# Transformer block mixing a gated delta-rule recurrence, softmax attention and feed-forward

A Trainium2 kernel in Tile, and a series of changes to it. Each change is traced through the code, then its result is given.

The kernel normalises `x`, projects it with split-precision matmuls (`mm3`) and runs a chunked recurrence in `rwkv_group(0)` and `rwkv_group(1)`, three head pairs and eight chunks each. Projection GEMMs listed in `SEQ` (`r`, `k`, `v`, `G`, `Q`, `K`, `V`) serve as filler work on the TensorEngine beside the recurrence; their results stay in SBUF or are spilled to DRAM tiles such as `d_v` and `d_gate`. Windowed softmax attention, gating, an output projection and a feed-forward layer follow. Tiles come from pools with few slots per tag (`hi` 2, `raw` 3, PSUM `mm` 3, `b` 2, `c` 2), and tracked reads and writes order all engines. In addition `join()` adds schedule-only edges that make matmuls recorded in `joined` wait for one step of a filler GEMM named in `JOINTS`.

## The inputs

The reference program's inputs, by name, type and shape:

~~~text
x: float32 [1, 512, 1024]
c: float32 [1, 1024]
w_ada: float32 [1, 1024, 6144]
b_ada: float32 [1, 6144]
g_pre_mix: float32 [1, 1024]
g_post_mix: float32 [1, 1024]
w_in: float32 [1, 1024, 6912]
mu_shift: float32 [1, 2560]
w0: float32 [1, 768]
w2: float32 [1, 64, 768]
a0: float32 [1, 768]
a2: float32 [1, 64, 768]
g2: float32 [1, 128, 768]
k_k: float32 [1, 768]
k_a: float32 [1, 768]
r_k: float32 [1, 12, 64]
lnx_w: float32 [1, 768]
lnx_b: float32 [1, 768]
w_a: float32 [1, 768, 1024]
w_b: float32 [1, 256, 1024]
w_out: float32 [1, 1024, 1024]
g_pre_ffn: float32 [1, 1024]
g_post_ffn: float32 [1, 1024]
w_ffn_in: float32 [1, 1024, 5632]
w_ffn_out: float32 [1, 2816, 1024]
~~~

## The kernel

This version passes the check below. Parts that the changes do not touch are left out, as marked.

~~~python
import math
from contextlib import ExitStack
import numpy as np
import concourse.bass as bass
import concourse.tile as tile
from concourse import mybir
from concourse._compat import with_exitstack
F32 = mybir.dt.float32
F32R = mybir.dt.float32r
AF = mybir.ActivationFunctionType
ALU = mybir.AluOpType
AX = mybir.AxisListType
PSUM = bass.MemoryType.PSUM
DRAM = bass.MemoryType.DRAM
P = 128
D = 1024
S = 512
KT = D // P
NTT = S // P
HD = 64
NPAIR = 6
GP = 3
NCH = 8
C = 64
DFF = 2816
NF = DFF // P
KAPPA = math.exp(-0.5)
NEG = -1.0e30
EPS = 1e-6
GN_EPS = 64e-5
V_MU = 0
V_W0, V_A0, V_KK, V_KA, V_RK, V_LW, V_LB = (20 + 6 * i for i in range(7))
V_BADA = 62
V_GM = 110
V_GF = 118
V_PM = 126
V_PF = 134
NV = 142
C_ID = 0
C_BO = 128
C_MS = 256
C_MI = 320
NC1 = 384
A_COS = 0
A_SIN = 512
# ... lines 46 to 49 left out
W_RK = 0
W_ATT = 14
W_GATE = 32
W_B = 48
W_OUT = 50
W_FI = 58
W_FO = W_FI + 2 * NF
NW = W_FO + NF
RK_ORDER = [(a, p) for p in range(6) for a in "vrk" if not (a == "k" and p < 3) and (a, p) != ("r", 0)]
PRI = 1665
AWB = 6
APRI = 6681
XE = [0, 0]
BT = ["bcbccbbcyb", "bcbbbccbyc"]
WT = "bcbcbcbc"
GT = "yc"
SEQ = ["K5 Q2 r2 A1 A1 v0 v2 r1 A1 N0 v1",
       "G1 G2 G4 k5 G5 G3 G7 k3 k4 G6 N1 A1 A1 G8 A1 v3 A1 A1 r3 A1 v4 A1 A1 G0 A1 A1 K3 A1 A1 Q4 A1 r5 A1 r4 v5 G13",
       "V5 V1 V0 V4 V2 K0 V3 Q0 K2 A1 A1 K4 A1 A1 Q1 A1 K1 A1 Q3 A1 Q5",
       "G9 G10 G11 G12 G15 G14"]
JOINTS = [("lora0", "v2", 5), ("gram01", "G4", 6), ("gram02", "k5", 7), ("inv0", "G8", 3),
          ("gram10", "v5", 4), ("inv1", "K0", 1)]
@with_exitstack
def block_kernel(ctx, tc, x, vec, cst, cst2, cst3, crow, ada, win0, lora, wts, wa, out):
    nc = tc.nc
    V, A, G = nc.vector, nc.scalar, nc.gpsimd
    const = ctx.enter_context(tc.tile_pool(name="const", bufs=1))
    wp = ctx.enter_context(tc.tile_pool(name="wp", bufs=2))
    pp = ctx.enter_context(tc.tile_pool(name="pp", bufs=1, space=PSUM))
    NB = {"mm": 3, "b": 2, "c": 2, "y": 1}
    dp = ctx.enter_context(tc.tile_pool(name="dp", bufs=1, space=DRAM))
    cnt = [0]
    def nm(s):
        cnt[0] += 1
        return f"{s}_{cnt[0]}"
    def bank(tag="b"):
        return pp.tile([P, 512], F32, tag=tag, name=nm("ps"), bufs=NB[tag])
    def r32(ap):
        return ap.bitcast(F32)
    def mm(o, l, r, start, stop):
        i = nc.tensor.matmul(o, l, r, start=start, stop=stop)
        if joint[0] is not None:
            joined.setdefault(joint[0], []).append(i)
        return i
    joint, joined, steps = [None], {}, {}
    def ins_of(i):
        return i.ins if hasattr(i, "ins") else i
    def join():
        for name, item, k in JOINTS:
            if name in joined and item in steps:
                for i in joined.pop(name):
                    tc.add_manual_dep(ins_of(i), ins_of(steps[item][k]).name,
                                      mybir.DependencyInfo(mybir.DependencyClass.NoSync, mybir.DependencyReason.DATA), reason="joint")
    def split(hi, lo, src):
        A.copy(hi, src)
        V.tensor_tensor(out=lo, in0=src, in1=r32(hi), op=ALU.subtract)
    def weights(i, pool=None, src=None, n=1024, bufs=None):
        with tc.high_priority():
            raw = wp.tile([P, 1024], F32, tag="raw", name=nm("raw"), bufs=3)[:, 0:n]
            nc.sync.dma_start(raw, wts[i] if src is None else src)
            if pool is None:
                hi = wp.tile([P, 1024], F32R, tag="hi", name=nm("hi"))[:, 0:n]
                lo = wp.tile([P, 1024], F32R, tag="lo", name=nm("lo"))[:, 0:n]
            else:
                hi = pool.tile([P, 1024], F32R, tag="hx", name=nm("hx"), bufs=bufs)
                lo = pool.tile([P, 1024], F32R, tag="lx", name=nm("lx"), bufs=bufs)
            split(hi, lo, raw)
        return hi, lo
    def mm3(o, wh, wl, ah, al, start, stop):
        mm(o, wh, ah, start, False)
        mm(o, wh, al, False, False)
        return mm(o, wl, ah, False, stop)
    vc = const.tile([P, NV], F32, name="vc")
    cs1 = const.tile([P, NC1], F32, name="cs1")
    small = const.tile([P, 64], F32, name="small")
    ident = cs1[:, C_ID:C_ID + P]
    blockones = cs1[:, C_BO:C_BO + P]
    m_gram = cs1[:, C_MS:C_MS + 2 * C]
    scanmask = const.tile([P, 520], mybir.dt.bfloat16, name="scanmask")
# ... lines 129 to 134 left out
    omu = const.tile([P, 20], F32, name="omu")
    oka = const.tile([P, 6], F32, name="oka")
    silur = const.tile([P, D], F32, name="silur")
    modv = const.tile([P, 48], F32, name="modv")
    modf = const.tile([P, 16], F32, name="modf")
    const.tile([P, 40], F32, name="pad_l")
    rpad = ctx.enter_context(tc.tile_pool(name="rpad", bufs=1, side="right"))
    rpad.tile([P, 120], F32, name="pad_r")
    def vcol(base, i):
        return vc[:, base + i:base + i + 1]
    def rstd_of(pool, ss, n, width, eps):
        t = pool.tile([P, width], F32, tag="rstd", name=nm("rstd"), bufs=2)
        A.activation(t, ss, AF.Sqrt, scale=1.0 / n, bias=eps)
        V.reciprocal(t, t)
        return t
    def ada_col(pool, tag, bufs, i, eng):
        aw = pool.tile([P, D], F32, tag=tag, name=nm("aw"), bufs=bufs)
        eng.dma_start(aw, ada[i])
        V.scalar_tensor_tensor(out=aw, in0=aw, scalar=1.0, in1=silur, op0=ALU.mult, op1=ALU.mult, accum_out=modv[:, i:i + 1])
    def ada_comb(q, gbase, comb, banks):
        cols = slice(8 * q, 8 * q + 8)
        V.tensor_tensor(out=modv[:, cols], in0=modv[:, cols], in1=vc[:, V_BADA + 8 * q:V_BADA + 8 * q + 8], op=ALU.add)
        V.tensor_tensor(out=modv[:, cols], in0=modv[:, cols], in1=vc[:, gbase:gbase + 8], op=ALU.mult)
        ps = bank(banks)
        nc.tensor.transpose(ps[0:8, 0:P], modv[:, cols], ident)
        A.copy(comb[0:8, 0:P], ps[0:8, 0:P])
        row = dp.tile([8, P], F32, name=f"row{q}")
        G.dma_start(row, comb[0:8, 0:P])
        G.dma_start(comb, row.rearrange("a b -> (a b)")[None, :].to_broadcast([P, D]))
    lo64, hi64 = slice(0, 64), slice(64, 128)
    d_gate = [dp.tile([P, S], F32, name=f"d_gate{i}") for i in range(16)]
    d_z = [dp.tile([P, S], F32, name=f"d_z{i}") for i in range(6)]
    d_q, d_k, d_v = ([[dp.tile([P, S], F32, name=f"d_{n}{g}{i}") for i in range(2)] for g in range(3)] for n in "qkv")
    phA = ExitStack()
    hp_ = phA.enter_context(tc.tile_pool(name="hp", bufs=1))
    hh = hp_.tile([P, KT, S], F32R, name="hh")
    hl = hp_.tile([P, KT, S], F32R, name="hl")
    gp = phA.enter_context(tc.tile_pool(name="gp", bufs=1))
    phR = ExitStack()
    lp = phR.enter_context(tc.tile_pool(name="lp", bufs=1))
    cs2 = lp.tile([P, NC2], F32, name="cs2")
    lw_h = lp.tile([P, S], F32R, name="lw_h")
    la_h = lp.tile([P, S], F32R, name="la_h")
    lw_l = lp.tile([P, S], F32R, name="lw_l")
    lg_h = lp.tile([P, S], F32R, name="lg_h")
    lg_l = lp.tile([P, S], F32R, name="lg_l")
    def tmp(tag="t", bufs=9):
        pool = gp if tag == "tg" else lp
        return pool.tile([P, S], F32, tag=tag, name=nm("t"), bufs=bufs)
    def shift_evac(ps, ci, dst):
        A.activation(dst, ps, AF.Copy, scale=omu[:, ci:ci + 1])
        V.scalar_tensor_tensor(out=dst[:, 1:S], in0=ps[:, 0:S - 1], scalar=vcol(V_MU, ci), in1=dst[:, 1:S], op0=ALU.mult, op1=ALU.add)
    def gemm_in(i, item=None):
        wh, wl = weights(i)
        ps = bank("mm")
        steps[item] = []
        for k in range(KT):
            w = slice(k * P, (k + 1) * P)
            steps[item].append(mm3(ps, wh[:, w], wl[:, w], hh[:, k, :], hl[:, k, :], k == 0, k == KT - 1))
        return ps
    def perm_view(t):
        return t.rearrange("p (r l) -> p l r", r=4)
    def nat_view(t):
        return t.rearrange("p (l r) -> p l r", r=4)
    def spill_qk(ps, g, hp, dst):
        sh = tmp("tg", 3)[:, 0:S]
        V.stream_shuffle(sh, ps, [i ^ 16 for i in range(32)])
        t1 = tmp("tg", 3)[:, 0:S]
        V.tensor_tensor(out=t1, in0=ps, in1=cs2[:, A_COS:A_COS + S], op=ALU.mult)
        V.tensor_tensor(out=sh, in0=sh, in1=cs2[:, A_SIN:A_SIN + S], op=ALU.mult)
        if g == 0:
            V.tensor_tensor(out=t1, in0=t1, in1=sh, op=ALU.add)
            G.dma_start(dst, t1)
        else:
            o = tmp("tg", 3)[:, 0:S]
            V.tensor_tensor(out=perm_view(o), in0=nat_view(t1), in1=nat_view(sh), op=ALU.add)
            G.dma_start(dst, o)
    pend = []
    ada_next = [16]
    def flush():
        while pend:
            pend.pop(0)()
    def spill_v(ps, g, dst):
        vt = tmp("tg", 3)[:, 0:S]
        A.copy(vt, ps)
        def rest():
            pt = bank("mm")
            for t in range(NTT):
                src = vt[:, t * P:(t + 1) * P] if g == 0 else vt.rearrange("p (l r) -> p r l", r=4)[:, t, :]
                nc.tensor.transpose(pt[:, t * P:(t + 1) * P], src, ident)
            o = tmp("tg", 3)[:, 0:S]
            A.copy(o, pt)
            G.dma_start(dst, o)
        pend.append(rest)
    def filler(i, item):
        ps = gemm_in(i, item)
        flush()
        return ps
    rkv = {}
    with ExitStack() as ph0:
        p0 = ph0.enter_context(tc.tile_pool(name="p0", bufs=1))
        xt = [p0.tile([P, D], F32, name=f"x{i}") for i in range(NTT)]
        ones = p0.tile([1, P], F32, name="ones")
        V.memset(ones, 1.0)
        cr = p0.tile([1, D], F32, name="cr")
# ... lines 240 to 242 left out
        for h in range(2):
            ps = bank()
            mm(ps, ones, cr[:, h * 512:(h + 1) * 512], True, True)
            (A.copy if h else V.tensor_copy)(silur[:, h * 512:(h + 1) * 512], ps)
        nc.scalar.dma_start(vc, vec)
        nc.scalar.dma_start(cs1, cst)
        ss = p0.tile([P, 4], F32, name="ss")
        for i in range(NTT):
            nc.sync.dma_start(xt[i], x[i * P:(i + 1) * P, :])
        rss = []
        for i in range(NTT):
            junk = p0.tile([P, D], F32, tag="junk", name=nm("junk"), bufs=2)
# ... lines 255 to 265 left out
        bp1 = p0.tile([P, 8], F32, name="bp1")
        V.tensor_scalar(out=bp1, in0=vc[:, V_BADA + 8:V_BADA + 16], scalar1=1.0, scalar2=None, op0=ALU.add)
        acc6 = [bank(t) for t in ("mm", "mm", "mm", "c", "c", "y")]
        xT = p0.tile([P, KT, S], F32, name="xT")
        def xpose(j):
            pt = bank()
            for i in range(NTT):
                nc.tensor.transpose(pt[:, i * P:(i + 1) * P], xt[i][:, j * P:(j + 1) * P], ident)
            A.copy(xT[:, j, :], pt)
        def stage(j):
            hi = wp.tile([P, 1024], F32R, tag="hi", name=nm("hi"))[:, 0:768]
            lo = wp.tile([P, 1024], F32R, tag="lo", name=nm("lo"))[:, 0:768]
            for q in ((1, 0) if j == 0 else (0, 1)):
                ada_col(p0, "aw", AWB, 8 * q + j, nc.sync)
            raw = wp.tile([P, 1024], F32, tag="raw", name=nm("raw"), bufs=3)[:, 0:768]
# ... lines 281 to 286 left out
            md = p0.tile([P, 2], F32, tag="md", name=nm("md"), bufs=2)
# ... lines 288 to 295 left out
            hf = p0.tile([P, S], F32, tag="hf", name=nm("hf"), bufs=2)
# ... lines 297 to 316 left out
        for rows, dst in ((lo64, lw_h), (hi64, la_h)):
            A.copy(dst[rows], t[rows])
            V.tensor_tensor(out=lw_l[rows], in0=t[rows], in1=r32(dst[rows]), op=ALU.subtract)
        V.tensor_copy(lw_h[hi64], r32(lw_h[lo64]))
        A.copy(la_h[lo64], r32(la_h[hi64]))
        t = tmp("tg", 3)[:, 0:S]
        shift_evac(acc6[1], 19, t)
        A.activation(t, t, AF.Sigmoid)
        split(lg_h, lg_l, t)
        for p in range(GP):
            rkv["k", p] = tmp()[:, 0:S]
            shift_evac(acc6[2 + p], 6 + p, rkv["k", p])
        rkv["r", 0] = tmp()[:, 0:S]
        shift_evac(acc6[5], 0, rkv["r", 0])
    rp = phR.enter_context(tc.tile_pool(name="rp", bufs=1))
    def rkv_tile(kind, pi):
        ci = {"r": 0, "k": 6, "v": 12}[kind] + pi
        ps = gemm_in(W_RK + RK_ORDER.index((kind, pi)), f"{kind}{pi}")
        rkv[kind, pi] = tmp()[:, 0:S]
        shift_evac(ps, ci, rkv[kind, pi])
    rnts = {}
    def key_norm(gi):
        ssq = lp.tile([P, GP, 8], F32, tag="ssq", name=nm("ssq"), bufs=2)
        for p in range(GP):
            pi = gi * GP + p
            k0 = rkv["k", pi]
            sq = tmp("tg", 3)[:, 0:S]
            A.activation(sq, k0, AF.Square, scale=vcol(V_KK, pi))
            pss = bank(BT[gi][0])
            for t in range(NTT):
                mm(pss[:, 2 * t:2 * t + 2], sq[:, t * P:(t + 1) * P], blockones[:, 0:P:64], True, True)
            V.tensor_scalar(out=ssq[:, p, :], in0=pss[:, 0:8], scalar1=1e-24, scalar2=None, op0=ALU.max)
        rnt = lp.tile([P, GP, 8], F32, tag="rnt", name=nm("rnt"), bufs=2)
        A.activation(rnt, ssq, AF.Sqrt)
        V.reciprocal(rnt, rnt)
        rnts[gi] = rnt
    def rwkv_group(gi):
        p0i = gi * GP
        raw = wp.tile([P, 1024], F32, tag="raw", name=nm("raw"), bufs=3)
        nc.sync.dma_start(raw[:, 0:384], lora[gi][:, 0:384])
        uw = lp.tile([P, 384], F32R, tag="uw", name=nm("uw"))
        ua = lp.tile([P, 384], F32R, tag="ua", name=nm("ua"))
        split(uw[lo64], uw[hi64], raw[lo64, 0:384])
        split(ua[hi64], ua[lo64], raw[hi64, 0:384])
        rnt = rnts[gi]
        Sg = [None] * GP
        AR = [None] * GP
        BN = [None] * GP
        bonus = [None] * GP
        UV = rp.tile([P, NCH, 2, GP, HD], F32, tag="UV", name=nm("UV"))
        G.memset(UV[0:64, 0], 0.0)
        dg = rp.tile([P, 32], F32, tag="dg", name=nm("dg"))[:, 0:(NCH - 1) * GP].rearrange("p (c a) -> p c a", a=GP)
        xg = rp.tile([P, 32, 32], F32, tag="yb", name=nm("xg"))
        G.memset(xg[:, :, GP * NCH:32], 0.0)
        scr = []
        for p in range(GP):
            pi = p0i + p
            cols = slice(p * P, (p + 1) * P)
            sgm = rp.tile([P, 2, NCH, 2 * C], F32, tag="Sg", name=nm("Sg"), bufs=3)
            Sg[p] = sgm
            scr.append(sgm.rearrange("p e c t -> p (e c t)"))
            joint[0] = f"lora{gi}"
            ps = bank(BT[gi][1])
            mm(ps, uw[:, cols], lw_h, True, False)
            mm(ps, uw[lo64, cols], lw_l[lo64], False, True)
            sg = scr[p][:, 0:520]
            sgv = sg.rearrange("p (c t) -> p c t", t=65)
            G.memset(sgv[:, :, 0:1], 0.0)
            A.activation(sgv[:, :, 1:65], ps.rearrange("p (c t) -> p c t", t=64), AF.Sigmoid, bias=vcol(V_W0, pi))
            ps = bank(BT[gi][2])
            mm(ps, ua[:, cols], la_h, True, False)
            mm(ps, ua[hi64, cols], lw_l[hi64], False, True)
            joint[0] = None
            A.activation(scr[p][:, 1040:1552], ps, AF.Sigmoid, bias=vcol(V_A0, pi))
        for p in range(GP):
            v = rkv["v", p0i + p]
            pt = bank(BT[gi][5])
            for t in range(NTT):
                nc.tensor.transpose(pt[:, t * P:(t + 1) * P], v[:, t * P:(t + 1) * P], ident)
            ptv = pt.rearrange("p (i e w) -> p i e w", i=NTT, e=2)
            for par in range(2):
                A.copy(UV[64:128, par::2, :, p, :], ptv[64 * par:64 * par + 64])
        for p in range(GP):
            pi = p0i + p
            sg, ep, a = scr[p][:, 0:520], scr[p][:, 520:1040], scr[p][:, 1040:1552]
            sgv = sg.rearrange("p (c t) -> p c t", t=65)
            V.tensor_tensor_scan(out=sg, data0=scanmask, data1=sg, initial=0.0, op0=ALU.mult, op1=ALU.add)
            mid = rp.tile([P, NCH], F32, tag="mid", name=nm("mid"), bufs=2)
            V.tensor_copy(mid, sgv[:, :, 32])
            V.tensor_tensor(out=sgv, in0=sgv, in1=mid[:, :, None].to_broadcast([P, NCH, 65]), op=ALU.subtract)
            dt_ = rp.tile([P, NCH - 1], F32, tag="dt", name=nm("dt"), bufs=2)
# ... lines 408 to 413 left out
            emv = em.rearrange("p (c t) -> p c t", t=65)[:, :, 1:65]
            k0 = rkv["k", pi]
            r, v = rkv["r", pi], rkv["v", pi]
            def ch(t):
                return t.rearrange("p (c t) -> p c t", t=64)
            ar = rp.tile([P, NCH, 2 * C], F32, tag="AR", name=nm("AR"), bufs=3)
            bk = rp.tile([P, NCH, 2 * C], F32, tag="BK", name=nm("BK"), bufs=3)
            AR[p] = ar
            prn = bank(BT[gi][3])
            rx = bk.rearrange("p c t -> p (c t)")[:, 0:S]
            A.copy(rx.rearrange("p (a v) -> p a v", v=HD), rnt[:, p, :, None].to_broadcast([P, 8, HD]))
            for t in range(NTT):
                nc.tensor.transpose(prn[:, t * P:(t + 1) * P], rx[:, t * P:(t + 1) * P], ident)
            kk = ar[:, :, C:2 * C]
            V.scalar_tensor_tensor(out=kk, in0=ch(k0), scalar=vcol(V_KK, pi), in1=ch(prn), op0=ALU.mult, op1=ALU.mult)
            V.tensor_tensor(out=ar[:, :, 0:C], in0=kk, in1=epv[:, :, 0:64], op=ALU.mult)
            V.tensor_tensor(out=kk, in0=kk, in1=ch(a), op=ALU.mult)
            V.tensor_tensor(out=bk[:, :, 0:C], in0=kk, in1=emv, op=ALU.mult)
            A.activation(a, a, AF.Identity, scale=vcol(V_KA, pi), bias=oka[:, pi:pi + 1])
            V.tensor_tensor(out=a, in0=a, in1=k0, op=ALU.mult)
            V.tensor_tensor(out=bk[:, :, C:2 * C], in0=ch(a), in1=emv, op=ALU.mult)
            V.tensor_tensor(out=ar[:, :, C:2 * C], in0=ch(r), in1=epv[:, :, 1:65], op=ALU.mult)
            V.scalar_tensor_tensor(out=r, in0=r, scalar=vcol(V_RK, pi), in1=a, op0=ALU.mult, op1=ALU.mult)
            sgm = Sg[p]
            joint[0] = f"gram{gi}{p}"
            for c0 in (0, 4):
                pgr = [bank(BT[gi][6]), bank(BT[gi][7])]
                for c in range(c0, c0 + 4):
                    for e in range(2):
                        rows = slice(64 * e, 64 * e + 64)
                        mm(pgr[e][:, (c - c0) * P:(c - c0 + 1) * P], bk[rows, c, :], ar[rows, c, :], True, True)
                for e in range(2):
                    V.tensor_tensor(out=sgm[:, e, c0:c0 + 4, :], in0=pgr[e].rearrange("p (c t) -> p c t", c=4),
                                    in1=m_gram[:, None, :].to_broadcast([P, 4, 2 * C]), op=ALU.mult)
            joint[0] = None
            for e in range(2):
                for b in range(2):
                    A.copy(xg[64 * e + 32 * b:64 * e + 32 * b + 32, :, p * NCH:(p + 1) * NCH],
                           sgm[32 * b:32 * b + 32, e, :, 32 * b:32 * b + 32].rearrange("p c t -> p t c"))
            BN[p] = bk
            for c0 in (0, 4):
                pt = bank(BT[gi][8 + c0 // 4])
                for c in range(4):
                    nc.tensor.transpose(pt[:, c * P:(c + 1) * P], bk[:, c0 + c, :], ident)
                A.copy(bk[:, c0:c0 + 4, :], pt.rearrange("p (c w) -> p c w", c=4))
        for p in range(GP):
            r, v = rkv["r", p0i + p], rkv["v", p0i + p]
            pbn = bank(BT[gi][4])
            mm(pbn, blockones, r, True, True)
            bo = rp.tile([P, S], F32, tag="bonus", name=nm("bonus"), bufs=3)
            V.tensor_tensor(out=bo, in0=v, in1=pbn, op=ALU.mult)
            bonus[p] = bo
        fU = rp.tile([P, 32, 32], F32, tag="N", name=nm("fU"))
        fT = rp.tile([P, 32, 32], F32, tag="fT", name=nm("fT"))
        fP = rp.tile([P, 384], F32, tag="tn", name=nm("fP"), bufs=2)
        V.transpose(fU, xg)
        G.memset(fT, 0.0)
        G.memset(fT.rearrange("p a b -> p (a b)")[:, 0:1024:33], 1.0)
        for t in range(31):
            n, m = 31 - t, t + 1
            cuts = [(0, n)] if n < 4 else [(0, n // 2), (n // 2, n)]
            prod = [fP[:, a * m:b * m].rearrange("p (a i) -> p a i", a=b - a) for a, b in cuts]
            for (a, b), pv in zip(cuts, prod):
# ... lines 477 to 481 left out
        t1a = rp.tile([32, 2, 32, 32], F32, tag="yb", name=nm("T1"))
        N = rp.tile([P, C, 32], F32, tag="N", name=nm("N"))
# ... lines 484 to 489 left out
        Qd = rp.tile([P, 2, NCH, 64], F32, tag="fT", name=nm("Qd"))
        G.memset(Qd[:, 0], 0.0)
        G.memset(Qd[:, 1], 0.0)
        for p in range(GP):
            pq = bank("c")
            joint[0] = f"inv{gi}" if p == 0 else None
            for c in range(NCH):
                for e in range(2):
                    mm(pq[64 * e + 32:64 * e + 64, c * 32:(c + 1) * 32], Sg[p][0:32, e, c, 32:64], t1a[:, e, :, p * NCH + c], True, True)
            joint[0] = None
            qs = Qd[:, p % 2]
            pqv = pq[:, 0:256].rearrange("p (c t) -> p c t", c=NCH)
            A.copy(qs[32:64, :, 0:32], pqv[32:64])
            V.tensor_copy(qs[96:128, :, 32:64], pqv[96:128])
            for e in range(2):
                (A.copy, V.tensor_copy)[XE[e]](Sg[p][0:64, e, :, 0:C], AR[p][64 * e:64 * e + 64, :, 0:C])
            pn = bank("c")
            for c in range(NCH):
                mm(pn[0:64, c * 32:(c + 1) * 32], qs[:, c, :], N[:, 32:64, p * NCH + c], True, True)
            pnv = pn[:, 0:256].rearrange("p (c t) -> p t c", c=NCH)
            A.copy(N[0:32, 32:64, p * NCH:(p + 1) * NCH], pnv[0:32])
            V.tensor_copy(N[64:96, 32:64, p * NCH:(p + 1) * NCH], pnv[32:64])
        yb = rp.tile([P, GP, NTT, 2, HD], F32, tag="yb", name=nm("yb"))
        st = rp.tile([P, NTT, GP, 2], F32, tag="st", name=nm("st"))
        vr = rp.tile([P, NTT, GP, 2], F32, tag="vr", name=nm("vr"))
        H = None
        Hs = []
        for c in range(NCH):
            px = bank("c")
            pxv = px[:, 0:GP * HD].rearrange("p (a v) -> p a v", a=GP)
            for p in range(GP):
                for e in range(2):
                    rows = slice(64 * e, 64 * e + 64)
                    mm(pxv[rows, p, :], Sg[p][:, e, c, 0:C], UV[:, c, e, p, :], True, True)
            xs = rp.tile([P, NCH * 32], F32, tag="xs", name=nm("xs"), bufs=2)[:, 0:GP * HD].rearrange("p (a v) -> p a v", a=GP)
            A.activation(xs, pxv, AF.Copy, scale=-1.0)
            pus = [bank("c"), bank("c")]
            for p in range(GP):
# ... lines 528 to 530 left out
            for e in range(2):
                (V.tensor_copy if e else A.copy)(UV[0:64, c, e, :, :], pus[e][64 * e:64 * e + 64, 0:GP * HD].rearrange("p (a v) -> p a v", a=GP))
            if c < NCH - 1:
                ph = bank("c")
                phv = ph[:, 0:GP * HD].rearrange("p (a v) -> p a v", a=GP)
                for p in range(GP):
                    for e in range(2):
                        rows = slice(64 * e, 64 * e + 64)
                        mm(phv[rows, p, :], BN[p][:, c, rows], UV[:, c, e, p, :], True, True)
                Hn = rp.tile([P, GP, HD], F32, tag="H", name=nm("H"), bufs=3)
                db = dg[:, c, :, None].to_broadcast([P, GP, HD])
                if c == 0:
                    V.tensor_tensor(out=Hn, in0=phv, in1=db, op=ALU.mult)
                else:
                    V.tensor_tensor(out=Hn, in0=H, in1=phv, op=ALU.add)
                    V.tensor_tensor(out=Hn, in0=Hn, in1=db, op=ALU.mult)
# ... lines 547 to 549 left out
            if c % 2 == 1:
# ... lines 551 to 565 left out
                sqt = rp.tile([P, 384], F32, tag="tn", name=nm("t"), bufs=2).rearrange("p (a e v) -> p a e v", a=GP, e=2)
                A.activation(sqt, yi, AF.Square)
                V.tensor_reduce(out=vr[:, i], in_=sqt, axis=AX.X, op=ALU.add)
            if c < NCH - 1:
                H = Hn
        raw = wp.tile([P, 1024], F32, tag="raw", name=nm("raw"), bufs=3)
        nc.sync.dma_start(raw[:, 0:384], lora[gi][:, 384:768])
        g_h = lp.tile([P, 384], F32R, tag="g_h", name=nm("g_h"))
        g_l = lp.tile([P, 384], F32R, tag="g_l", name=nm("g_l"))
# ... lines 575 to 578 left out
        for p in range(GP):
            pi = p0i + p
            V.tensor_tensor(out=yb[:, p], in0=yb[:, p], in1=vr[:, :, p, :, None].to_broadcast([P, NTT, 2, HD]), op=ALU.mult)
            pt = bank(GT[0])
            for i in range(NTT):
                nc.tensor.transpose(pt[:, i * P:(i + 1) * P], yb[:, p, i].rearrange("p e v -> p (e v)"), ident)
            z = bonus[p]
            V.scalar_tensor_tensor(out=z, in0=pt, scalar=vcol(V_LW, pi), in1=bonus[p], op0=ALU.mult, op1=ALU.add)
            pg = bank(GT[1])
            cols_g = slice(p * P, (p + 1) * P)
            mm3(pg, g_h[:, cols_g], g_l[:, cols_g], lg_h, lg_l, True, True)
            V.scalar_tensor_tensor(out=z, in0=z, scalar=vcol(V_LB, pi), in1=pg, op0=ALU.add, op1=ALU.mult)
            G.dma_start(d_z[pi], z)
    def gate_tile(i):
        ps = filler(W_GATE + i, f"G{i}")
        g = tmp("tg", 3)[:, 0:S]
        A.activation(g, ps, AF.Sigmoid)
        G.dma_start(d_gate[i], g)
    last_mm = [None]
    def run(seq):
        for item in seq.split():
            kind, n = item[0], int(item[1:])
            if kind in "rkv":
                rkv_tile(kind, n)
            elif kind == "G":
                gate_tile(n)
            elif kind == "N":
                key_norm(n)
            elif kind == "V":
                spill_v(filler(W_ATT + (n // 2) * 6 + 4 + n % 2, item), n // 2, d_v[n // 2][n % 2])
            elif kind == "Q":
                spill_qk(filler(W_ATT + (n // 2) * 6 + n % 2, item), n // 2, n % 2, d_q[n // 2][n % 2])
            elif kind == "K":
                spill_qk(filler(W_ATT + (n // 2) * 6 + 2 + n % 2, item), n // 2, n % 2, d_k[n // 2][n % 2])
            elif kind == "A":
                for _ in range(n):
                    with tc.high_priority(APRI):
                        ada_col(wp, "raw", 3, ada_next[0], nc.sync)
                    ada_next[0] += 1
        flush()
        join()
    run(SEQ[0])
    with tc.high_priority(PRI):
        rwkv_group(0)
# ... lines 623 to 628 left out
    zp = phZ.enter_context(tc.tile_pool(name="zp", bufs=1, side="right"))
    zh = zp.tile([P, 8, S], F32R, name="zh")
    zl = zp.tile([P, 8, S], F32R, name="zl")
    phAtt = ExitStack()
    ap_ = phAtt.enter_context(tc.tile_pool(name="ap", bufs=1))
    cs3 = ap_.tile([P, NC3], F32, name="cs3")
    nc.scalar.dma_start(cs3, cst3)
    qT = [[ap_.tile([P, S], F32, name=f"q{g}{i}") for i in range(2)] for g in range(3)]
    kT = [[ap_.tile([P, S], F32, name=f"k{g}{i}") for i in range(2)] for g in range(3)]
    VN = [ap_.tile([P, NTT, 2, 192], F32, name=f"VN{g}") for g in range(3)]
    for g in range(3):
        G.memset(VN[g][:, :, :, 64:128], 1.0)
        for hp in range(2):
            for q in range(2):
                G.dma_start(VN[g][:, :, hp, 128 * q:128 * q + 64], d_v[g][hp].rearrange("p (t a b) -> p t a b", t=NTT, a=2)[:, :, q, :])
    for hp in range(2):
        for g in range(3):
            nc.scalar.dma_start(qT[g][hp], d_q[g][hp])
            nc.scalar.dma_start(kT[g][hp], d_k[g][hp])
    mxs = ap_.tile([P, 12, 4], F32, name="mxs")
    Ss = [ap_.tile([P, 1920], F32, tag="S", name=nm("S"), bufs=4) for _ in range(4)]
    for hp in range(2):
        js = (2 * hp, 2 * hp + 1)
        heads = [slice(0, 64), slice(64, 128)]
        def scores(g, cuts):
            bs = [bank("b"), bank("c")]
            for o, q, k in cuts:
                for e in range(2):
                    mm(bs[e][:, o], qT[g][hp][heads[e], q], kT[g][hp][heads[e], k], True, True)
            return bs
        def cut(a, b):
            return slice(a * P, b * P)
        for e, b0 in enumerate(scores(0, [(cut(0, 1), cut(0, 1), cut(0, 1)), (cut(1, 3), cut(1, 2), cut(0, 2))])):
            V.scalar_tensor_tensor(out=Ss[js[e]][:, 0:384], in0=b0[:, 0:384], scalar=0.125, in1=cs3[:, A_M0:A_M0 + 384], op0=ALU.mult, op1=ALU.add)
# ... lines 663 to 665 left out
        for g in (1, 2):
            mcol = A_M0 if g == 1 else A_M2
            for e, b in enumerate(scores(g, [(cut(r, r + 1),) * 3 for r in range(4)])):
                V.scalar_tensor_tensor(out=Ss[js[e]][:, 384 + 512 * g:896 + 512 * g].rearrange("p (a b) -> p a b", a=4), in0=b.rearrange("p (a b) -> p a b", a=4), scalar=0.125,
# ... lines 670 to 679 left out
    r1 = ap_.tile([4, S], F32, name="r1")
    Mn = ap_.tile([4, S], F32, name="Mn")
# ... lines 682 to 688 left out
    negM = ap_.tile([P, 8, 4], F32, name="negM")
    V.tensor_scalar(out=negM.rearrange("p a b -> p (a b)"), in0=pb[:, 0:32], scalar1=-1.0, scalar2=None, op0=ALU.mult)
    for hp in range(2):
        pos = []
        for e in range(2):
# ... lines 694 to 703 left out
            for blk in range(4):
# ... lines 705 to 709 left out
                ptS = ap_.tile([P, 512], F32, tag="PT", name=nm("PT"), bufs=4)
# ... lines 711 to 733 left out
        den = ap_.tile([P, S], F32, tag="den", name=nm("den"))
# ... lines 735 to 737 left out
        oo = ap_.tile([P, S], F32, tag="oo", name=nm("oo"))
# ... lines 739 to 741 left out
    for i in range(6):
        zt = ap_.tile([P, S], F32, tag="zt", name=nm("zt"), bufs=2)
# ... lines 744 to 749 left out
    xp = ctx.enter_context(tc.tile_pool(name="xp", bufs=1))
    comb_f = xp.tile([P, D], F32, name="comb_f")
    x2 = [xp.tile([P, D], F32, name=f"x2_{i}") for i in range(NTT)]
    phO = ExitStack()
    mp = phO.enter_context(tc.tile_pool(name="mp", bufs=1))
    mh = mp.tile([P, KT, S], F32R, name="mh")
    ml = mp.tile([P, KT, S], F32R, name="ml")
    comb_m = mp.tile([P, D], F32, name="comb_m")
# ... lines 758 to 760 left out
    with ExitStack() as phY:
        yp = phY.enter_context(tc.tile_pool(name="yp", bufs=1))
        wbs = [weights(W_B + h, yp, bufs=2) for h in range(2)]
        for ct in range(KT):
            ga = yp.tile([P, S], F32, tag="ga", name=nm("ga"), bufs=4)
            gb = yp.tile([P, S], F32, tag="gb", name=nm("gb"), bufs=4)
# ... lines 767 to 786 left out
    h2p = phH.enter_context(tc.tile_pool(name="h2p", bufs=1, side="right"))
    h2h = h2p.tile([P, KT, S], F32R, name="h2h")
    h2l = h2p.tile([P, KT, S], F32R, name="h2l")
    op_ = phO.enter_context(tc.tile_pool(name="op", bufs=1))
    op_.tile([P, 80], F32, name="pad_o")
    ow = phO.enter_context(tc.tile_pool(name="ow", bufs=6))
    def natural_gemm(w0, nk, ah, al, tail, pool):
        accs = [[bank("mm"), bank("mm")], [bank("mm"), bank("c")], [bank("c"), bank("y")], [bank("b"), bank("b")]]
        def part(k, wh, wl, i, hs=(0, 1)):
            t = slice(i * P, (i + 1) * P)
            for (l, w, first, last) in ((ah, wh, True, False), (al, wh, False, False), (ah, wl, False, True)):
                for h in hs:
                    mm(accs[i][h], l[:, k, t], w[:, h * 512:(h + 1) * 512], k == 0 and first, k == nk - 1 and last)
# ... lines 800 to 809 left out
    def post_norm(pool, acc, comb, res, dst, out_rows=None):
        ss = pool.tile([P, 2], F32, tag="ss2", name=nm("ss2"), bufs=2)
        us = []
        for h in range(2):
            jk = pool.tile([P, 512], F32, tag="jk", name=nm("jk"), bufs=2)
            A.activation(jk, acc[h], AF.Square, accum_out=ss[:, h:h + 1])
            u = pool.tile([P, 512], F32, tag="pn", name=nm("pn"), bufs=4)
# ... lines 817 to 826 left out
    for i, acc in natural_gemm(W_OUT, KT, mh, ml, 4, ow):
        post_norm(op_, acc, comb_m, x2[i], x2[i])
        s1 = op_.tile([P, 1], F32, tag="s1", name=nm("s1"), bufs=2)
        xn = op_.tile([P, D], F32, tag="xn", name=nm("xn"), bufs=2)
# ... lines 831 to 834 left out
        if i % 2 == 1:
            t0 = (i - 1) * P
            for j2 in range(KT // 2):
# ... lines 838 to 842 left out
                for jj in range(2):
                    j = 2 * j2 + jj
                    hf = op_.tile([P, 256], F32, tag="hf2", name=nm("hf2"), bufs=2)
# ... lines 846 to 850 left out
    def ffn_mm(ps, w, t):
        wh, wl = w
        for k in range(KT):
            ws = slice(k * P, (k + 1) * P)
            mm3(ps[:, t], wh[:, ws], wl[:, ws], h2h[:, k, t], h2l[:, k, t], k == 0, k == KT - 1)
# ... lines 856 to 861 left out
    fp = ctx.enter_context(tc.tile_pool(name="fp", bufs=1))
    fh = fp.tile([P, NF, S], F32R, name="fh")
    fl = fp.tile([P, NF, S], F32R, name="fl")
    def ffn_evac(i, pu, pg):
        u = fp.tile([P, S], F32, tag="u", name=nm("u"), bufs=3)
        A.activation(u, pu, AF.Silu)
        V.tensor_tensor(out=u, in0=u, in1=pg, op=ALU.mult)
        split(fh[:, i, :], fl[:, i, :], u)
    ffn_evac(0, b0[0], b0[1])
    ffn_evac(1, b0[2], b0[3])
    ep_ = ctx.enter_context(tc.tile_pool(name="ep", bufs=1))
# ... lines 873 to 882 left out
    fo = ctx.enter_context(tc.tile_pool(name="fo", bufs=4, side="right"))
    for i, acc in natural_gemm(W_FO, NF, fh, fl, 4, fo):
        ot = ep_.tile([P, D], F32, tag="aw2", name=nm("ot"), bufs=3)
# ... lines 886 to 916 left out
    def cols(v):
        return v.reshape(-1, P).T
# ... lines 919 to 929 left out
    def ct(w):
        k = w.shape[0] // P
        n = w.shape[1] // P
        return w.reshape(k, P, n, P).transpose(2, 1, 0, 3).reshape(n, P, k * P)
# ... lines 934 to 949 left out
def kernel(**inputs):
# ... lines 951 to 957 left out
    for n, a in arrays.items():
        feeds[f"in_{n}_dram"] = a
        args[n] = nc.dram_tensor(f"in_{n}_dram", a.shape, _mybir.dt.from_np(a.dtype), kind="ExternalInput").ap()
    o = nc.dram_tensor("out_0_dram", (S, D), _mybir.dt.float32, kind="ExternalOutput").ap()
# ... lines 962 to 966 left out
~~~

## The check

Each version is built for the chip and then run in the instruction-level simulator with its race detector on. The run must end, and the outputs must be finite and agree with the reference within bounds. A version can fail by a data race (a PSUM bank conflict among them), a semaphore race, a deadlock, NaN or inf, wrong values, a read of memory that it has not written, or a refusal by the build. The simulator fills memory that was never written with NaN and refuses most reads of bytes that still belong to an earlier tile. Tile gives a tile its slot at its first write; tiles of one tag take their slots in the order in which the code first writes them, while other ready work may be reordered; a deadlock over slots is found when the kernel is built.

## Change 1, to the kernel above

~~~diff
--- before.py
+++ after.py
@@ -616,7 +616,6 @@
                         ada_col(wp, "raw", 3, ada_next[0], nc.sync)
                     ada_next[0] += 1
         flush()
-        join()
     run(SEQ[0])
     with tc.high_priority(PRI):
         rwkv_group(0)
@@ -639,12 +638,10 @@
     for g in range(3):
         G.memset(VN[g][:, :, :, 64:128], 1.0)
         for hp in range(2):
-            for q in range(2):
-                G.dma_start(VN[g][:, :, hp, 128 * q:128 * q + 64], d_v[g][hp].rearrange("p (t a b) -> p t a b", t=NTT, a=2)[:, :, q, :])
-    for hp in range(2):
-        for g in range(3):
             nc.scalar.dma_start(qT[g][hp], d_q[g][hp])
             nc.scalar.dma_start(kT[g][hp], d_k[g][hp])
+            for q in range(2):
+                nc.scalar.dma_start(VN[g][:, :, hp, 128 * q:128 * q + 64], d_v[g][hp].rearrange("p (t a b) -> p t a b", t=NTT, a=2)[:, :, q, :])
     mxs = ap_.tile([P, 12, 4], F32, name="mxs")
     Ss = [ap_.tile([P, 1920], F32, tag="S", name=nm("S"), bufs=4) for _ in range(4)]
     for hp in range(2):
~~~

The change deletes the `join()` call at the end of `run`, and issues the `VN` loads with `nc.scalar.dma_start` instead of `G.dma_start`, in one loop with the `qT` and `kT` loads. Two things are to be checked: whether the schedule still finds a slot for every tile without the `JOINTS` edges, and whether each `VN` load follows the `G` write of its `d_v` tile.

`join()` is where `tc.add_manual_dep` is called. Each edge is `NoSync`: it makes a recorded matmul wait in the schedule for one filler step and carries no data. With the call gone, `mm` still appends to `joined` and `gemm_in` to `steps`, and neither is consumed. The order of first writes per tag (`hi`, `raw`, `mm`, `tg`) comes from the code and stays, as do the data dependencies. Apart from the moved loads, which take no shared slot, every instruction therefore keeps a subset of the waits under which the kernel already schedules, and a subset of waits closes no new circle of slots.

`spill_v` writes `d_v[g][hp]` by `G.dma_start(dst, o)` inside `rest`, and the `flush()` calls in `filler` and `run` trace every `rest` before the loads. `d_v` holds pool tiles, so each scalar-queue load gets a wait for that write's completion. The Trainium skill, page "DMA: Bandwidth & Descriptors", states that a shared queue does not order two DMAs, so leaving the `G` queue loses no order. The loads fill columns 0:64 and 128:192, clear of the `G.memset` of 64:128.

Verdict: it passes the check.

Result: the version passed the check.

## Change 2, to the kernel above

~~~diff
--- before.py
+++ after.py
@@ -68,7 +68,9 @@
        "V5 V1 V0 V4 V2 K0 V3 Q0 K2 A1 A1 K4 A1 A1 Q1 A1 K1 A1 Q3 A1 Q5",
        "G9 G10 G11 G12 G15 G14"]
 JOINTS = [("lora0", "v2", 5), ("gram01", "G4", 6), ("gram02", "k5", 7), ("inv0", "G8", 3),
-          ("gram10", "v5", 4), ("inv1", "K0", 1)]
+          ("gram10", "v5", 4), ("inv1", "K0", 1),
+          ("chunk11", "Q0", 1), ("chunk12", "Q0", 7), ("chunk13", "K2", 5), ("chunk14", "K4", 3), ("chunk15", "Q1", 2),
+          ("chunk16", "K1", 0), ("chunk17", "K1", 6)]
 @with_exitstack
 def block_kernel(ctx, tc, x, vec, cst, cst2, cst3, crow, ada, win0, lora, wts, wa, out):
     nc = tc.nc
@@ -516,11 +518,13 @@
         Hs = []
         for c in range(NCH):
             px = bank("c")
+            joint[0] = f"chunk{gi}{c}"
             pxv = px[:, 0:GP * HD].rearrange("p (a v) -> p a v", a=GP)
             for p in range(GP):
                 for e in range(2):
                     rows = slice(64 * e, 64 * e + 64)
                     mm(pxv[rows, p, :], Sg[p][:, e, c, 0:C], UV[:, c, e, p, :], True, True)
+            joint[0] = None
             xs = rp.tile([P, NCH * 32], F32, tag="xs", name=nm("xs"), bufs=2)[:, 0:GP * HD].rearrange("p (a v) -> p a v", a=GP)
             A.activation(xs, pxv, AF.Copy, scale=-1.0)
             pus = [bank("c"), bank("c")]
~~~

The change labels the `px` matmuls of each chunk in `joined` and adds `JOINTS` entries tying `chunk11` to `chunk17` to steps of `Q0`, `K2`, `K4`, `Q1` and `K1`. Two things are to be checked: whether the new edges form no cycle with the data and slot dependencies of those steps, and whether `joint[0]` holds each chunk's label for the `px` matmuls alone.

The new entries make `chunk11` to `chunk17` wait for `Q0` steps 1 and 7, `K2` step 5, `K4` step 3, `Q1` step 2 and `K1` steps 0 and 6. `SEQ[2]` lists these as `Q0 K2 … K4 … Q1 … K1`, so the targets rise with the chunk number. A filler step reads its own weights, `hh` and `hl`. Its `hi` and `lo` slots are freed by its matmuls, its `mm` bank by evacuation into `tg`, and those `tg` tiles by filler work and `G.dma_start`. `rwkv_group` takes no `mm` or `tg` slot, and its second `raw` tile occupies one of three, leaving two to circulate. Waits run from chunk to filler and none runs back, so no cycle forms.

The label is set after `px = bank("c")` and returns to `None` after the loop, which makes `GP` × 2 = 6 `mm` calls. Each name therefore holds six `px` matmuls, and the `ph` matmuls are traced with `None`. `chunk10` and the group 0 chunk names have no entry and stay in `joined` unused.

Verdict: it passes the check.

Result: the version passed the check.

## Change 3, on top of change 2

~~~diff
--- before.py
+++ after.py
@@ -69,6 +69,7 @@
        "G9 G10 G11 G12 G15 G14"]
 JOINTS = [("lora0", "v2", 5), ("gram01", "G4", 6), ("gram02", "k5", 7), ("inv0", "G8", 3),
           ("gram10", "v5", 4), ("inv1", "K0", 1),
+          ("chunk01", "r3", 7), ("chunk02", "v4", 5), ("chunk03", "G0", 4), ("chunk04", "K3", 3),
           ("chunk11", "Q0", 1), ("chunk12", "Q0", 7), ("chunk13", "K2", 5), ("chunk14", "K4", 3), ("chunk15", "Q1", 2),
           ("chunk16", "K1", 0), ("chunk17", "K1", 6)]
 @with_exitstack
@@ -498,7 +499,6 @@
             for c in range(NCH):
                 for e in range(2):
                     mm(pq[64 * e + 32:64 * e + 64, c * 32:(c + 1) * 32], Sg[p][0:32, e, c, 32:64], t1a[:, e, :, p * NCH + c], True, True)
-            joint[0] = None
             qs = Qd[:, p % 2]
             pqv = pq[:, 0:256].rearrange("p (c t) -> p c t", c=NCH)
             A.copy(qs[32:64, :, 0:32], pqv[32:64])
@@ -518,7 +518,6 @@
         Hs = []
         for c in range(NCH):
             px = bank("c")
-            joint[0] = f"chunk{gi}{c}"
             pxv = px[:, 0:GP * HD].rearrange("p (a v) -> p a v", a=GP)
             for p in range(GP):
                 for e in range(2):
~~~

The change adds `JOINTS` entries for `chunk01` to `chunk04`, and removes the `joint[0]` reset after the `pq` matmuls and the chunk label before the `px` matmuls. Two things are to be checked: whether the `pn` matmuls recorded under `inv0` and `inv1` can carry those edges without a cycle, and whether `join()` handles chunk entries consistently with what `joined` holds.

`joint[0] = f"inv{gi}" if p == 0 else None` now has no reset behind it within a pass. Pair 0 records its 16 `pq` matmuls and then its 8 `pn` matmuls; pass `p == 1` sets `None` before its first `pq`. Each `inv` name thus holds 24 matmuls that wait for step 3 of `G8` or step 1 of `K0`. The `pn` matmuls read `qs`, which `A.copy` and `V.tensor_copy` fill from `pq`, so they already ran after the 16 matmuls that carry those edges. A `G8` or `K0` step reads weights, `hh` and `hl` and needs an `mm` bank; it uses nothing that `pn` produces. The eight added edges under each `inv` name close no cycle.

At the `px` matmuls `joint[0]` is `None`, set on passes 1 and 2, so `joined` never holds a `chunk` name. `if name in joined and item in steps` is false for all eleven chunk entries and `joined.pop` is not reached for them. The `px` matmuls keep their tracked dependencies on `Sg`, `UV` and the `c` banks.

Verdict: it passes the check.

Result: the version passed the check.

## Change 4, on top of change 1

~~~diff
--- before.py
+++ after.py
@@ -68,7 +68,10 @@
        "V5 V1 V0 V4 V2 K0 V3 Q0 K2 A1 A1 K4 A1 A1 Q1 A1 K1 A1 Q3 A1 Q5",
        "G9 G10 G11 G12 G15 G14"]
 JOINTS = [("lora0", "v2", 5), ("gram01", "G4", 6), ("gram02", "k5", 7), ("inv0", "G8", 3),
-          ("gram10", "v5", 4), ("inv1", "K0", 1)]
+          ("gram10", "v5", 4), ("inv1", "K0", 1),
+          ("chunk01", "r3", 7), ("chunk02", "v4", 5), ("chunk03", "G0", 4), ("chunk04", "K3", 3),
+          ("chunk11", "Q0", 1), ("chunk12", "Q0", 7), ("chunk13", "K2", 5), ("chunk14", "K4", 3), ("chunk15", "Q1", 2),
+          ("chunk16", "K1", 0), ("chunk17", "K1", 6)]
 @with_exitstack
 def block_kernel(ctx, tc, x, vec, cst, cst2, cst3, crow, ada, win0, lora, wts, wa, out):
     nc = tc.nc
@@ -118,7 +121,7 @@
     def mm3(o, wh, wl, ah, al, start, stop):
         mm(o, wh, ah, start, False)
         mm(o, wh, al, False, False)
-        return mm(o, wl, ah, False, stop)
+        mm(o, wl, ah, False, stop)
     vc = const.tile([P, NV], F32, name="vc")
     cs1 = const.tile([P, NC1], F32, name="cs1")
     small = const.tile([P, 64], F32, name="small")
@@ -184,13 +187,12 @@
     def shift_evac(ps, ci, dst):
         A.activation(dst, ps, AF.Copy, scale=omu[:, ci:ci + 1])
         V.scalar_tensor_tensor(out=dst[:, 1:S], in0=ps[:, 0:S - 1], scalar=vcol(V_MU, ci), in1=dst[:, 1:S], op0=ALU.mult, op1=ALU.add)
-    def gemm_in(i, item=None):
+    def gemm_in(i):
         wh, wl = weights(i)
         ps = bank("mm")
-        steps[item] = []
         for k in range(KT):
             w = slice(k * P, (k + 1) * P)
-            steps[item].append(mm3(ps, wh[:, w], wl[:, w], hh[:, k, :], hl[:, k, :], k == 0, k == KT - 1))
+            mm3(ps, wh[:, w], wl[:, w], hh[:, k, :], hl[:, k, :], k == 0, k == KT - 1)
         return ps
     def perm_view(t):
         return t.rearrange("p (r l) -> p l r", r=4)
@@ -226,8 +228,8 @@
             A.copy(o, pt)
             G.dma_start(dst, o)
         pend.append(rest)
-    def filler(i, item):
-        ps = gemm_in(i, item)
+    def filler(i):
+        ps = gemm_in(i)
         flush()
         return ps
     rkv = {}
@@ -331,7 +333,7 @@
     rp = phR.enter_context(tc.tile_pool(name="rp", bufs=1))
     def rkv_tile(kind, pi):
         ci = {"r": 0, "k": 6, "v": 12}[kind] + pi
-        ps = gemm_in(W_RK + RK_ORDER.index((kind, pi)), f"{kind}{pi}")
+        ps = gemm_in(W_RK + RK_ORDER.index((kind, pi)))
         rkv[kind, pi] = tmp()[:, 0:S]
         shift_evac(ps, ci, rkv[kind, pi])
     rnts = {}
@@ -375,7 +377,6 @@
             sgm = rp.tile([P, 2, NCH, 2 * C], F32, tag="Sg", name=nm("Sg"), bufs=3)
             Sg[p] = sgm
             scr.append(sgm.rearrange("p e c t -> p (e c t)"))
-            joint[0] = f"lora{gi}"
             ps = bank(BT[gi][1])
             mm(ps, uw[:, cols], lw_h, True, False)
             mm(ps, uw[lo64, cols], lw_l[lo64], False, True)
@@ -386,16 +387,7 @@
             ps = bank(BT[gi][2])
             mm(ps, ua[:, cols], la_h, True, False)
             mm(ps, ua[hi64, cols], lw_l[hi64], False, True)
-            joint[0] = None
             A.activation(scr[p][:, 1040:1552], ps, AF.Sigmoid, bias=vcol(V_A0, pi))
-        for p in range(GP):
-            v = rkv["v", p0i + p]
-            pt = bank(BT[gi][5])
-            for t in range(NTT):
-                nc.tensor.transpose(pt[:, t * P:(t + 1) * P], v[:, t * P:(t + 1) * P], ident)
-            ptv = pt.rearrange("p (i e w) -> p i e w", i=NTT, e=2)
-            for par in range(2):
-                A.copy(UV[64:128, par::2, :, p, :], ptv[64 * par:64 * par + 64])
         for p in range(GP):
             pi = p0i + p
             sg, ep, a = scr[p][:, 0:520], scr[p][:, 520:1040], scr[p][:, 1040:1552]
@@ -435,7 +427,6 @@
             V.tensor_tensor(out=ar[:, :, C:2 * C], in0=ch(r), in1=epv[:, :, 1:65], op=ALU.mult)
             V.scalar_tensor_tensor(out=r, in0=r, scalar=vcol(V_RK, pi), in1=a, op0=ALU.mult, op1=ALU.mult)
             sgm = Sg[p]
-            joint[0] = f"gram{gi}{p}"
             for c0 in (0, 4):
                 pgr = [bank(BT[gi][6]), bank(BT[gi][7])]
                 for c in range(c0, c0 + 4):
@@ -445,7 +436,6 @@
                 for e in range(2):
                     V.tensor_tensor(out=sgm[:, e, c0:c0 + 4, :], in0=pgr[e].rearrange("p (c t) -> p c t", c=4),
                                     in1=m_gram[:, None, :].to_broadcast([P, 4, 2 * C]), op=ALU.mult)
-            joint[0] = None
             for e in range(2):
                 for b in range(2):
                     A.copy(xg[64 * e + 32 * b:64 * e + 32 * b + 32, :, p * NCH:(p + 1) * NCH],
@@ -516,6 +506,7 @@
         Hs = []
         for c in range(NCH):
             px = bank("c")
+            joint[0] = f"chunk{gi}{c}"
             pxv = px[:, 0:GP * HD].rearrange("p (a v) -> p a v", a=GP)
             for p in range(GP):
                 for e in range(2):
@@ -590,7 +581,7 @@
             V.scalar_tensor_tensor(out=z, in0=z, scalar=vcol(V_LB, pi), in1=pg, op0=ALU.add, op1=ALU.mult)
             G.dma_start(d_z[pi], z)
     def gate_tile(i):
-        ps = filler(W_GATE + i, f"G{i}")
+        ps = filler(W_GATE + i)
         g = tmp("tg", 3)[:, 0:S]
         A.activation(g, ps, AF.Sigmoid)
         G.dma_start(d_gate[i], g)
@@ -605,11 +596,11 @@
             elif kind == "N":
                 key_norm(n)
             elif kind == "V":
-                spill_v(filler(W_ATT + (n // 2) * 6 + 4 + n % 2, item), n // 2, d_v[n // 2][n % 2])
+                spill_v(filler(W_ATT + (n // 2) * 6 + 4 + n % 2), n // 2, d_v[n // 2][n % 2])
             elif kind == "Q":
-                spill_qk(filler(W_ATT + (n // 2) * 6 + n % 2, item), n // 2, n % 2, d_q[n // 2][n % 2])
+                spill_qk(filler(W_ATT + (n // 2) * 6 + n % 2), n // 2, n % 2, d_q[n // 2][n % 2])
             elif kind == "K":
-                spill_qk(filler(W_ATT + (n // 2) * 6 + 2 + n % 2, item), n // 2, n % 2, d_k[n // 2][n % 2])
+                spill_qk(filler(W_ATT + (n // 2) * 6 + 2 + n % 2), n // 2, n % 2, d_k[n // 2][n % 2])
             elif kind == "A":
                 for _ in range(n):
                     with tc.high_priority(APRI):
~~~

The change removes the `steps` bookkeeping, `mm3`'s return value, the lora and gram labels and the loop copying transposed `v` into `UV`, and adds chunk labels and `JOINTS` entries. Two things are to be checked: whether nothing that still runs needs `steps` or `mm3`'s result, and whether `UV[64:128]` is written before the matmuls that read `UV[:, c, e, p, :]`.

The version it starts from never calls `join()`, so `steps` was filled by `gemm_in` and not consumed. In the printed lines the result of `mm3` went only into `steps[item].append(...)`; `ffn_mm` and the `pg` call drop it. `gemm_in` loses its second parameter together with both callers, `rkv_tile` and `filler`, and the calls for `G`, `V`, `Q` and `K` pass one argument. The chunk label without a reset only lengthens lists in `joined`. This place holds.

The deleted loop contained `A.copy(UV[64:128, par::2, :, p, :], ...)`, which put the transposed `v` into the upper half of `UV`. The writes that stand are `G.memset(UV[0:64, 0], 0.0)`, the copies from `pus` into `UV[0:64, c, e, :, :]` and the copies from `Hn` into `UV[0:64, c + 1]`: partitions 0 to 63. At chunk 0 of group 0, `mm(pxv[rows, p, :], Sg[p][:, e, c, 0:C], UV[:, c, e, p, :], True, True)` contracts over all 128 partitions.

`rp` is opened after `ph0` has closed, and partitions 64 to 127 of `UV` still belong to old tiles of `p0`, such as `x0`. The read is refused. A chip would multiply leftover data in place of `v`.

Verdict: it reads memory that it has not written, or goes out of bounds.

Result: the version read memory that it had not written, or went out of bounds.

~~~text
RuntimeError: Attempt to read data for sbuf tensor UV_138_866 (id: 143) accessed memory that's potentially conflicting with
  - x0_144 (line 238, id: 23)
~~~

## Change 5, on top of change 2

~~~diff
--- before.py
+++ after.py
@@ -437,7 +437,6 @@
             V.tensor_tensor(out=ar[:, :, C:2 * C], in0=ch(r), in1=epv[:, :, 1:65], op=ALU.mult)
             V.scalar_tensor_tensor(out=r, in0=r, scalar=vcol(V_RK, pi), in1=a, op0=ALU.mult, op1=ALU.mult)
             sgm = Sg[p]
-            joint[0] = f"gram{gi}{p}"
             for c0 in (0, 4):
                 pgr = [bank(BT[gi][6]), bank(BT[gi][7])]
                 for c in range(c0, c0 + 4):
@@ -447,7 +446,6 @@
                 for e in range(2):
                     V.tensor_tensor(out=sgm[:, e, c0:c0 + 4, :], in0=pgr[e].rearrange("p (c t) -> p c t", c=4),
                                     in1=m_gram[:, None, :].to_broadcast([P, 4, 2 * C]), op=ALU.mult)
-            joint[0] = None
             for e in range(2):
                 for b in range(2):
                     A.copy(xg[64 * e + 32 * b:64 * e + 32 * b + 32, :, p * NCH:(p + 1) * NCH],
~~~

The change removes the two `joint[0]` assignments around the gram matmuls, leaving the gram entries in `JOINTS`. Two things are to be checked: whether `joint[0]` is `None` when the gram matmuls are traced and `join()` copes with names absent from `joined`, and whether the gram matmuls keep their data and `pgr` bank ordering without the `G4`, `k5` and `v5` edges.

The last assignment before the gram loop is `joint[0] = None` behind the lora matmuls of pair 2. Between the two, the `UV` and `prn` transposes call `nc.tensor.transpose` directly and record nothing. All gram matmuls are therefore traced with `None`: 2 × 4 × 2 = 16 per pair. `join()` tests `name in joined` first, so `gram01`, `gram02` and `gram10` are skipped without a lookup error.

Each gram matmul reads `bk[rows, c, :]` and `ar[rows, c, :]`, written by the `V.tensor_tensor` calls traced above it, and the tracked read-after-write makes it wait for them. The removed edges pointed at `G4`, `k5` and `v5`, which write neither tile. Four chunks of 128 columns fill one 512-column bank per `e`. The two `pgr` banks use tags `b` and `c` in either group, with two slots each. `V.tensor_tensor(out=sgm[:, e, c0:c0 + 4, :], ...)` reads a bank before its slot can go to a later tile. The edges were `NoSync`, so only schedule waits disappear, and dropping waits closes no circle.

Verdict: it passes the check.

Result: the version passed the check.

## Change 6, to the kernel above

~~~diff
--- before.py
+++ after.py
@@ -492,11 +492,9 @@
         G.memset(Qd[:, 1], 0.0)
         for p in range(GP):
             pq = bank("c")
-            joint[0] = f"inv{gi}" if p == 0 else None
             for c in range(NCH):
                 for e in range(2):
                     mm(pq[64 * e + 32:64 * e + 64, c * 32:(c + 1) * 32], Sg[p][0:32, e, c, 32:64], t1a[:, e, :, p * NCH + c], True, True)
-            joint[0] = None
             qs = Qd[:, p % 2]
             pqv = pq[:, 0:256].rearrange("p (c t) -> p c t", c=NCH)
             A.copy(qs[32:64, :, 0:32], pqv[32:64])
~~~

The change removes the two `joint[0]` assignments around the `pq` matmuls, so nothing is recorded under `inv0` or `inv1`. Two things are to be checked: whether `joint[0]` is already `None` where the `pq` matmuls are traced, and whether the `pq` matmuls stay correctly ordered after the writes of `t1a` and `Sg` without the edges to `G8` and `K0`.

The last assignment before the `pq` loop is the `joint[0] = None` that follows the gram matmuls of pair 2. The `pbn` matmuls come after it and leave it alone. All 16 × 3 = 48 `pq` matmuls of a group are traced with `None`, so `inv0` and `inv1` never enter `joined`, and `join()` passes over both entries because it tests `name in joined`.

A `pq` matmul reads `Sg[p][0:32, e, c, 32:64]` and `t1a`. `Sg[p]` is the tile `sgm` that `V.tensor_tensor(out=sgm[:, e, c0:c0 + 4, :], ...)` filled, and both operands are pool tiles, so their earlier writes are tracked and waited for. The removed edges pointed at GEMM steps of `G8` and `K0`, which write neither operand. The later copy into `Sg[p][0:64, e, :, 0:C]` overwrites columns 32:64 that `pq` reads. It is traced after the reads, so write-after-read holds it back. The `pq` bank is one of two `c` slots and is released only after `A.copy` and `V.tensor_copy` have read `pqv`.

Verdict: it passes the check.

Result: the version passed the check.

## Change 7, on top of change 5

~~~diff
--- before.py
+++ after.py
@@ -437,6 +437,7 @@
             V.tensor_tensor(out=ar[:, :, C:2 * C], in0=ch(r), in1=epv[:, :, 1:65], op=ALU.mult)
             V.scalar_tensor_tensor(out=r, in0=r, scalar=vcol(V_RK, pi), in1=a, op0=ALU.mult, op1=ALU.mult)
             sgm = Sg[p]
+            joint[0] = f"gram{gi}{p}"
             for c0 in (0, 4):
                 pgr = [bank(BT[gi][6]), bank(BT[gi][7])]
                 for c in range(c0, c0 + 4):
@@ -446,6 +447,7 @@
                 for e in range(2):
                     V.tensor_tensor(out=sgm[:, e, c0:c0 + 4, :], in0=pgr[e].rearrange("p (c t) -> p c t", c=4),
                                     in1=m_gram[:, None, :].to_broadcast([P, 4, 2 * C]), op=ALU.mult)
+            joint[0] = None
             for e in range(2):
                 for b in range(2):
                     A.copy(xg[64 * e + 32 * b:64 * e + 32 * b + 32, :, p * NCH:(p + 1) * NCH],
@@ -522,7 +524,6 @@
                 for e in range(2):
                     rows = slice(64 * e, 64 * e + 64)
                     mm(pxv[rows, p, :], Sg[p][:, e, c, 0:C], UV[:, c, e, p, :], True, True)
-            joint[0] = None
             xs = rp.tile([P, NCH * 32], F32, tag="xs", name=nm("xs"), bufs=2)[:, 0:GP * HD].rearrange("p (a v) -> p a v", a=GP)
             A.activation(xs, pxv, AF.Copy, scale=-1.0)
             pus = [bank("c"), bank("c")]
~~~

The change restores the `joint[0]` assignments around the gram matmuls and removes the reset to `None` after the `px` matmuls. Two things are to be checked: whether the gram matmuls alone are recorded under the gram names, and whether the set of matmuls recorded under `chunk17` when `join()` runs can be tied to step 6 of `K1` without a cycle.

The gram label is set directly before the `c0` loop and cleared directly after it. In between stand 16 `mm` calls per pair, all of them gram matmuls, so the gram names hold what they should.

`joint[0] = f"chunk{gi}{c}"` is no longer cleared; inside the loop the next chunk overwrites it. After chunk 7 of group 1 it stays `chunk17`. The GEMMs of `SEQ[2]` are traced next, and each of their `mm` calls is appended to `chunk17`, 24 per item. `join()` then makes all of them wait for step 6 of `K1`, the twelfth GEMM of that list.

`V5` and `V1` hold the two `hi` slots, and their matmuls, which would free them, wait for `K1`. The split of `V0` finds no `hi` slot, so `V0`, `V4` and `V2` keep the three `raw` slots and the load for `K0` waits. `K1` loads after `K0`, so step 6 never runs and the circle closes at build. The first steps of `K1` also wait for its step 6, but its weights never get a slot, so that second circle is not reached.

Verdict: it deadlocks.

Result: the version deadlocked.

~~~text
DeadlockException: Deadlock detected!
Tile hi_557_3560 (needed by I-3562, InstTensorCopy from kernel.py::106) is waiting for a slot of tag 'hi' of pool 'wp' (bufs=2); all of that tag's slots are held by hi_545_3486, hi_550_3519.
Tile raw_577_3681 (needed by I-3682, InstDMACopy from kernel.py::111) is waiting for a slot of tag 'raw' of pool 'wp' (bufs=3); all of that tag's slots are held by raw_556_3558, raw_563_3599, raw_570_3640.
If the tiles on a line above must be live at the same time, raise bufs= for their tag or give some of them another tag.
  line 965, in kernel: with _tile.TileContext(nc) as tc:
~~~
